# A change to a kernel

A Trainium2 kernel in Tile. Each change is traced through the code before it is run; then its result is given, and at the end why.

## The inputs

From the reference program:

~~~python
D_MODEL = 1024
BATCH = 1
SEQ = 1024
DEPTH = 2
DEC_BATCH = 8
DEC_SEQ = 16
PAST_LEN = 256
CHUNK = 64
HEAD_DIM = 64
N_HEADS_A = 8
BAND_CHUNKS = 8
BAND_PAST = BAND_CHUNKS * CHUNK
MAX_REL = 128
N_HEADS_B = 4
WIDTH_A = N_HEADS_A * HEAD_DIM
WIDTH_B = N_HEADS_B * 2 * HEAD_DIM
ATTN_IN = 3 * WIDTH_A + 3 * WIDTH_B
ATTN_OUT = WIDTH_A + WIDTH_B
CONV_WIDTH = 3
D_FF = -(-8 * D_MODEL // (3 * 256)) * 256
ROPE_THETA = 10000.0
EPS = 1e-6
Q_BLOCK = 128
NEG = -1e30
N_ATTN_LAYERS = (DEPTH + 1) // 2
N_CONV_LAYERS = DEPTH // 2
kernel_name = "chunk_stream_hybrid_band_diff_conv"
_drawn_inputs = setup_inputs
def setup_inputs(seed: int = 0) -> dict:
    key = jax.random.key(seed)
    ks = jax.random.split(key, 32)
    f = jnp.float32
    a_past = min(BAND_PAST, PAST_LEN)
    nrm = lambda k, shape, scale: jax.random.normal(k, shape, f) * scale
    return {
        'x_prompt': nrm(ks[0], (BATCH, SEQ, D_MODEL), 1.0),
        'x_sample': nrm(ks[1], (DEC_BATCH, DEC_SEQ, D_MODEL), 1.0),
        'cache_a_k': nrm(ks[2], (N_ATTN_LAYERS, DEC_BATCH, a_past, N_HEADS_A, HEAD_DIM), 1.0),
        'cache_a_v': nrm(ks[3], (N_ATTN_LAYERS, DEC_BATCH, a_past, N_HEADS_A, HEAD_DIM), 1.0),
        'cache_b_k': nrm(ks[4], (N_ATTN_LAYERS, DEC_BATCH, PAST_LEN, N_HEADS_B, 2, HEAD_DIM), 1.0),
        'cache_b_v': nrm(ks[5], (N_ATTN_LAYERS, DEC_BATCH, PAST_LEN, N_HEADS_B, 2 * HEAD_DIM), 1.0),
        'state_conv': nrm(ks[6], (N_CONV_LAYERS, DEC_BATCH, CONV_WIDTH - 1, D_MODEL), 1.0),
        'norm_mix': 1.0 + nrm(ks[7], (DEPTH, D_MODEL), 0.02),
        'norm_ffn': 1.0 + nrm(ks[8], (DEPTH, D_MODEL), 0.02),
        'norm_final': 1.0 + nrm(ks[9], (D_MODEL,), 0.02),
        'w_attn_in': nrm(ks[10], (N_ATTN_LAYERS, D_MODEL, ATTN_IN), D_MODEL ** -0.5),
        'w_attn_out': nrm(ks[11], (N_ATTN_LAYERS, ATTN_OUT, D_MODEL), ATTN_OUT ** -0.5),
        'rel_bias': nrm(ks[12], (N_ATTN_LAYERS, N_HEADS_A, 2 * MAX_REL + 1), 0.1),
        'lambda_q1': nrm(ks[13], (N_ATTN_LAYERS, HEAD_DIM), 0.1),
        'lambda_k1': nrm(ks[14], (N_ATTN_LAYERS, HEAD_DIM), 0.1),
        'lambda_q2': nrm(ks[15], (N_ATTN_LAYERS, HEAD_DIM), 0.1),
        'lambda_k2': nrm(ks[16], (N_ATTN_LAYERS, HEAD_DIM), 0.1),
        'subln_g': 1.0 + nrm(ks[17], (N_ATTN_LAYERS, 2 * HEAD_DIM), 0.02),
        'w_conv_in': nrm(ks[18], (N_CONV_LAYERS, D_MODEL, 3 * D_MODEL), D_MODEL ** -0.5),
        'conv_w': nrm(ks[19], (N_CONV_LAYERS, CONV_WIDTH, D_MODEL), CONV_WIDTH ** -0.5),
        'w_conv_out': nrm(ks[20], (N_CONV_LAYERS, D_MODEL, D_MODEL), D_MODEL ** -0.5),
        'w_ffn_gate': nrm(ks[21], (DEPTH, D_MODEL, D_FF), D_MODEL ** -0.5),
        'w_ffn_up': nrm(ks[22], (DEPTH, D_MODEL, D_FF), D_MODEL ** -0.5),
        'w_ffn_down': nrm(ks[23], (DEPTH, D_FF, D_MODEL), D_FF ** -0.5),
    }
def setup_inputs(seed=0):
    import zlib
    import numpy as np
    out = dict(_drawn_inputs(seed))
    spreads = {}
    factors = {'norm_ffn': 2.728, 'norm_final': 2.846, 'rel_bias': 7.019, 'subln_g': 3.652}
    for name, (base, spread) in spreads.items():
        noise = np.random.default_rng([zlib.crc32(name.encode()), seed]).standard_normal(out[name].shape)
        drawn = base * np.exp(spread * noise) if base else spread * noise
        out[name] = __import__('jax').numpy.asarray(drawn.astype(out[name].dtype))
    for name, factor in factors.items():
        out[name] = (out[name] * factor).astype(out[name].dtype)
    return out
~~~

## The kernel

This version passes the check below. Parts that the changes do not touch are left out, as marked.

~~~python
import heapq
import math
from contextlib import ExitStack
import numpy as np
import concourse.bass as bass
import concourse.tile as tile
from concourse import mybir
from concourse.masks import make_identity
F32 = mybir.dt.float32
F32R = mybir.dt.float32r
I32 = mybir.dt.int32
AF = mybir.ActivationFunctionType
# ... lines 13 to 15 left out
P = 128
D = 1024
SEQ = 1024
DB, DS = 8, 16
NS = DB * DS
T = SEQ + NS
NB = 3
BLK = T // NB
KT = D // P
FF = 2816
FT = FF // P
PAST = 256
HD = 64
NHA, NHB = 8, 4
# ... lines 30 to 46 stand in the diff
ETAG = {"sq": "ot", "ssq": "se", "diag": "pT", "rb": "rb"}
TURN = 6
RBUFS = {"st": 6, "k": 2, "q": 2, "v": 4, "pT": 2, "ot": 2, "kc": 1, "vc": 1, "se": 3, "os": 2, "ks": 1, "qbd": 2, "vn": 1,
         "smask": 1, "bmask": 1, "rb": 3}
GBUFS = ({"bias": 2, "sb": 1, "e": 9}, {"tab": 2, "e": 5})
class Loom:
    def __init__(self):
        self.now, self.n, self.heap = 0, 0, []
    def spawn(self, gen, wait=0):
        self.n += 1
        heapq.heappush(self.heap, (self.now + wait, self.n, gen))
    def step(self):
        self.now += 1
        while self.heap and self.heap[0][0] <= self.now:
            at, n, gen = heapq.heappop(self.heap)
            wait = next(gen, None)
            if wait is not None:
                heapq.heappush(self.heap, (at + wait, n, gen))
    def drain(self):
        while self.heap:
            self.step()
class Banks:
    def __init__(self, tc, name, bufs):
        self.tc, self.name, self.bufs = tc, name, bufs
    def __enter__(self):
        self.stack = ExitStack().__enter__()
        self.pools = {t: self.stack.enter_context(self.tc.tile_pool(name=f"{self.name}{t}", bufs=n, space=PSUM, reuse_waits="tile")) for t, n in self.bufs.items()}
# ... lines 74 to 76 left out
    def tile(self, shape, dt, tag, name):
        return self.pools[tag].tile(shape, dt, tag=tag, name=name)
class K:
# ... lines 80 to 83 left out
        self.cp = pool("const", 1)
# ... lines 85 to 87 left out
        self.late = []
    def tmp(self, name, shape, dt=F32, bufs=2):
        self.n += 1
        return self.tp.tile(list(shape), dt, tag=name, name=f"{name}_{self.n}", bufs=bufs)
    def get(self, tag, name, shape, dt=F32):
        self.n += 1
        pool, bufs = (self.rp, RBUFS[tag]) if tag in RBUFS else (self.gp, self.gbufs[tag])
# ... lines 95 to 97 left out
    def early(self, name, dt=F32):
        return self.get(ETAG[name], name, (P, BLK), dt)
    def psum(self, pp, tag, shape=(P, BLK)):
        self.n += 1
        return pp.tile(list(shape), F32, tag=tag, name=f"ps_{tag}_{self.n}")
    def consts(self):
        nc, i, cp = self.nc, self.i, self.cp
        self.ident = cp.tile([P, P], F32, name="ident")
# ... lines 106 to 114 left out
    def weights(self, src):
        nc = self.nc
        self.n += 1
        n = self.n
        raw = self.wp.tile([P, 8, P], F32, tag="wr", name=f"wr_{n}", bufs=2)
        nc.sync.dma_start(raw, src)
        hi = self.wp.tile([P, 8, P], F32R, tag="wh", name=f"wh_{n}", bufs=self.wbufs)
        lo = self.wp.tile([P, 8, P], F32R, tag="wl", name=f"wl_{n}", bufs=self.wbufs)
        nc.scalar.copy(hi, raw)
        nc.vector.tensor_tensor(lo, raw, hi.bitcast(F32), ALU.subtract)
        return hi, lo
    def mm3(self, ps, pairs, step=None):
        nc = self.nc
        n = len(pairs)
        for j, (wh, wl, xh, xl) in enumerate(pairs):
            nc.tensor.matmul(ps, wh, xh, start=(j == 0), stop=False)
            nc.tensor.matmul(ps, wh, xl, start=False, stop=False)
            nc.tensor.matmul(ps, wl, xh, start=False, stop=(j == n - 1))
            if step is not None:
                step()
        self.tick()
    def tick(self):
        for late in self.late:
            late[0] -= 1
        due = [late for late in self.late if late[0] <= 0]
        self.late = [late for late in self.late if late[0] > 0]
        for late in due:
            late[1]()
    def product(self, ps, w, h, c, step=None):
        self.mm3(ps, [(w[0][:, k, :], w[1][:, k, :], h[k][0][:, c], h[k][1][:, c]) for k in range(KT)], step)
    def begin_norm(self, gi, htile, pp, tag, tmp=None, early=False):
        return {"gi": gi, "h": [None] * KT, "rb": [None] * NB, "acc": [None] * NB, "new": htile, "pp": pp, "tag": tag, "tmp": tmp or self.small, "early": early}
    def norm_tile(self, st, m, b, xb):
        nc = self.nc
        c = slice(b * BLK, (b + 1) * BLK)
        if st["new"] is not None:
            if st["h"][m] is None:
                st["h"][m] = (st["new"]("hh"), st["new"]("hl"))
            hi, lo = st["h"][m]
            gs = self.g[:, st["gi"], m:m + 1]
            if st["early"] and m % 2:
                nc.gpsimd.tensor_scalar(hi[:, c], xb, gs, 1.0, ALU.mult, ALU.mult)
            else:
                nc.scalar.activation(hi[:, c], xb, AF.Copy, scale=gs)
            nc.vector.scalar_tensor_tensor(lo[:, c], xb, gs, hi[:, c].bitcast(F32), ALU.mult, ALU.subtract)
        if not st["early"]:
            self.norm_sum(st, m, b, xb)
    def norm_sum(self, st, m, b, xb):
        nc = self.nc
        tp = st["tmp"]
        sq = tp("sq")
        nc.scalar.activation(sq, xb, AF.Square)
        if st["new"] is None:
            nc.scalar.activation(xb, xb, AF.Copy, scale=self.g[:, st["gi"], m:m + 1])
        if st["acc"][b] is None:
            st["acc"][b] = sq
        else:
            acc = tp("ssq")
            eng = nc.vector if (st["early"] and m > 2) or (st["new"] is None and (m % 2 or m > 5)) else nc.gpsimd
            eng.tensor_tensor(acc, st["acc"][b], sq, ALU.add)
            st["acc"][b] = acc
# ... lines 176 to 183 stand in the diff
                rest = self.norm_end(st, b)
                while self.late:
                    self.late.pop(0)[1]()
                rest()
    def norm_end(self, st, b):
        tp = st["tmp"]
        ps = self.sums(st["pp"], st["tag"], st["acc"][b])
        r = self.rstd(ps[:, :3], D, *[self.tmp(t, (P, 3)) for t in "vty"])
        dg = self.diagonals(r, tp)
        def rest():
            q = self.spread(st["pp"], st["tag"], dg)
            rb = st["rb"][b] = tp("rb")
            self.nc.scalar.copy(rb, q)
            if "then" in st:
                st["then"](b, q, rb)
        return rest
    def sums(self, pp, tag, sq):
        ps = self.psum(pp, tag)
        for j in range(3):
            self.nc.tensor.matmul(ps[:, j:j + 1], sq[:, j * P:(j + 1) * P], self.ones[:, 0:1], start=True, stop=True)
        return ps
    def rstd(self, sums, width, v, t, y):
# ... lines 206 to 209 left out
        for _ in range(3):
# ... lines 211 to 214 left out
    def diagonals(self, r, tp):
        nc = self.nc
        parts = self.tmp("rp", (P, 2, 3), F32R)
        nc.vector.tensor_copy(parts[:, 0], r)
        nc.vector.tensor_tensor(parts[:, 1], r, parts[:, 0].bitcast(F32), ALU.subtract)
        out = []
        for p in range(2):
            dg = tp("diag", F32R)
            for j in range(3):
                c, by = slice(j * P, (j + 1) * P), parts[:, p, j:j + 1].bitcast(F32)
                if p == 0:
                    nc.scalar.activation(dg[:, c], self.ident, AF.Copy, scale=by)
                else:
                    nc.gpsimd.tensor_scalar(dg[:, c], self.ident, by, 1.0, ALU.mult, ALU.mult)
            out.append(dg)
        return out
    def spread(self, pp, tag, dg):
        ps = self.psum(pp, tag)
        for p in range(2):
            self.nc.tensor.matmul(ps, self.onesr, dg[p], start=(p == 0), stop=(p == 1))
        return ps
    def accumulate(self, pp, x, y, wsrc, step=None, banks="g"):
        nc = self.nc
        nk = len(y)
        per = 8 // nk
        cut = [slice(b * BLK, (b + 1) * BLK) for b in range(NB)]
        for mg in range(KT // per):
            w = self.weights(wsrc[mg])
            for m in range(mg * per, (mg + 1) * per):
                for b in range(NB):
                    mm = m % per
                    ps = self.psum(pp, banks[(m * NB + b) % len(banks)], (P, 512))[:, :BLK]
                    self.mm3(ps, [(w[0][:, mm * nk + k, :], w[1][:, mm * nk + k, :], y[k][0][:, cut[b]], y[k][1][:, cut[b]]) for k in range(nk)], step)
                    nc.vector.tensor_tensor(x[m][:, cut[b]], ps, x[m][:, cut[b]], ALU.add)
    def lam(self):
        nc, i, cp = self.nc, self.i, self.cp
# ... lines 251 to 269 left out
        gs = cp.tile([P, 1], F32, name="subls")
# ... lines 271 to 283 left out
    def project(self, pp, st, g, ft, loom, order, w, banks=""):
# ... lines 285 to 288 left out
        for n, (kind, b) in enumerate(order):
# ... lines 290 to 294 left out
            rb = st["rb"][b]
# ... lines 296 to 314 left out
            hi = self.get("st", "zh", (P, BLK), F32R)
            lo = self.get("st", "zl", (P, BLK), F32R)
            by = 0.125 if kind == 0 else 1.0
# ... lines 318 to 328 left out
                    nc.gpsimd.tensor_scalar(u["ks"], zs, 1.0, 1.0, ALU.mult, ALU.mult)
# ... lines 330 to 344 left out
    def out_k(self, g, ft, b, z, np_):
        nc, o = self.nc, self.o
        first = SEQ - 512 if g == 0 else 0
# ... lines 348 to 351 left out
    def out_v(self, g, ft, b, z):
        nc, o = self.nc, self.o
        first = SEQ - 512 if g == 0 else 0
# ... lines 355 to 386 left out
        ks = self.get("k", "k", (P, SEQ), F32R)
# ... lines 388 to 476 left out
        first = 4 * gr
# ... lines 478 to 516 left out
    def values_b(self, pp, loom, v, tiles, h, p):
# ... lines 518 to 520 left out
        def out(kp, both):
            order = (2 * kp, 2 * kp + 1) if kp < p else (2 * kp + 1, 2 * kp)
# ... lines 523 to 543 left out
    def sample(self, pp, loom, g, ft, u):
# ... lines 545 to 552 left out
        for half in range(2):
# ... lines 554 to 558 left out
            new, old = (0, P) if half == 0 else (PAST, 0)
            nc.tensor.matmul(ps[:, new:new + P], qb[:, half * P:(half + 1) * P], u["ks"], start=True, stop=True)
# ... lines 561 to 605 left out
    def subln(self, pp, h):
        nc = self.nc
        for b in range(NB):
# ... lines 609 to 611 left out
            sq = self.get("st", "osq", (P, BLK))
# ... lines 613 to 616 left out
            dg = self.diagonals(r, self.stage)
# ... lines 618 to 621 left out
    def attention(self, c):
# ... lines 623 to 626 left out
        self.od = [qk(f"o{g}", T) for g in range(2)]
        self.on = qk("on", T)
# ... lines 629 to 631 left out
        pool = lambda st_, name, **kw: st_.enter_context(tc.tile_pool(name=name, bufs=1, reuse_waits="tile", **kw))
# ... lines 633 to 635 left out
        pp = right.enter_context(Banks(tc, "ps1", {"g": 2, "s": 3, "t": 2, "v": 1}))
# ... lines 637 to 639 left out
        def new(name):
            self.n += 1
            return hp.tile([P, T], F32R, tag="h", name=f"{name}_{self.n}", bufs=2 * KT)
        st = self.begin_norm(0, new, pp, "t", self.early, early=True)
        self.gp, self.gbufs = pool(group, "attn1", side="right"), GBUFS[1]
        w0 = {}
        for b in range(NB):
            if b < 2:
                w0[1 + b] = self.weights(i["w_in"][12 + 4 * (1 + b)])
            xs = []
# ... lines 650 to 668 left out
        for g in (1, 0):
            for ft in range(4):
                order = plain
                if g == 1 and ft == 0:
                    order = [(kind, b) for b in range(NB) for kind in (1, 2)] + plain[3:6]
# ... lines 674 to 685 left out
        self.xp = pool(c, "x")
        x = [self.xtile(f"x{m}") for m in range(KT)]
        self.yp = pool(c, "y")
        def heads(src, which):
            out = []
            for h in which:
                hi, lo = self.yslot("oh"), self.yslot("ol")
                for b in range(NB):
                    cc = slice(b * BLK, (b + 1) * BLK)
                    t = self.get("st", "o", (P, BLK))
                    nc.sync.dma_start(t, src[h][:, cc])
                    nc.scalar.copy(hi[:, cc], t)
                    nc.vector.tensor_tensor(lo[:, cc], t, hi[:, cc].bitcast(F32), ALU.subtract)
                out.append((hi, lo))
            return out
        y0 = heads(self.on, (0, 1))
        for m in range(KT):
# ... lines 703 to 716 stand in the diff
    def yslot(self, name, dt=F32R):
        self.n += 1
        return self.yp.tile([P, T], dt, tag="y", name=f"{name}_{self.n}", bufs=NY)
    def take(self, name):
        assert self.free, "no slot is free"
        which = self.free.pop(0)
# ... lines 723 to 728 stand in the diff
            self.free.append(s[1])
# ... lines 730 to 738 stand in the diff
        self.turn[name] = self.turn.get(name, 0) + 1
        t = self.bits[at // 3][:, at % 3 * BLK:(at % 3 + 1) * BLK]
        return t if dt == F32R else t.bitcast(F32)
    def piece(self, tag="r", dt=F32, bufs=RAWS):
        self.n += 1
        return self.wp.tile([P, 4, P], dt, tag=tag, name=f"{tag}_{self.n}", bufs=bufs)
# ... lines 745 to 747 left out
        return t
    def part(self, raw):
        hi, lo = self.piece("h", F32R, PARTS), self.piece("l", F32R, PARTS)
        self.halve(hi, lo, raw)
        return hi, lo
# ... lines 753 to 760 stand in the diff
                return None
            st["t"][p, z] = (self.take(f"t{p}h"), self.take(f"t{p}l"))
        return [s[0].rearrange("p (k c) -> p k c", k=2) for s in st["t"][p, z]]
    def sides(self, st, x, j):
        nc = self.nc
        z, kk = j // 2, j % 2
        x1, x2 = x[j], x[j + 4]
# ... lines 768 to 829 stand in the diff
            t = self.piece()
            nc.vector.tensor_tensor(t, x_, y, ALU.add)
            return t
# ... lines 833 to 916 stand in the diff
                xp = xi[:, :W]
# ... lines 918 to 962 stand in the diff
        self.nc.sync.dma_start(raw, self.yd[f])
        self.halve(hi[0], lo[0], raw)
        return hi, lo
# ... lines 966 to 986 stand in the diff
            ys = [self.load_y(f) for f in range(f0, f0 + nk)]
            f0 += nk
            self.pairs(pp, x, ys, wsrc[c], st if c == len(chunks) - 1 else None)
    def down_last(self, pp, x, wsrc, chunks):
        nc, o = self.nc, self.o
        f0 = 0
        for c, nk in enumerate(chunks[:-1]):
            self.pairs(pp, x, [self.load_y(f) for f in range(f0, f0 + nk)], wsrc[c])
            f0 += nk
        nk = chunks[-1]
        ys = [self.load_y(f) for f in range(f0, f0 + nk)]
        w = {}
        for j in range(KT // 2):
            hi, lo = (self.take(n)[0][:, :2 * nk * P].rearrange("p (k c) -> p k c", c=P) for n in ("wh", "wl"))
            for z in range(2):
                w[j + 4 * z] = part = hi[:, z * nk:(z + 1) * nk, :], lo[:, z * nk:(z + 1) * nk, :]
                self.halve(*part, self.raw(wsrc[-1][j, z]))
        self.bits = [self.take("bits")[0] for _ in range(5)]
        self.turn = {}
        st = self.begin_norm(4, None, pp, "n")
        def final(b, q, rb):
            for m in (5, 0, 6, 1, 7, 2, 3, 4):
# ... lines 1009 to 1013 left out
                nc.sync.dma_start(o["yT"][m][:, b * BLK:(b + 1) * BLK], xb)
        st["then"] = final
        for b in range(NB):
            c = slice(b * BLK, (b + 1) * BLK)
            for m in range(KT):
                ps = self.psum(pp, "g", (P, 512))[:, :BLK]
                self.mm3(ps, [(w[m][0][:, k, :], w[m][1][:, k, :], ys[k][0][0][:, c], ys[k][1][0][:, c]) for k in range(nk)])
                nc.vector.tensor_tensor(x[m][:, c], ps, x[m][:, c], ALU.add)
                self.norm_tile(st, m, b, x[m][:, c])
    def run(self):
# ... lines 1024 to 1026 left out
        self.yd = self.dp.tile([FT, P, T], F32, name="yd")
        self.xd = self.dp.tile([KT, P, T], F32, name="xd")
        x, y = self.attention(c)
        with ExitStack() as c:
            pool = lambda name, **kw: c.enter_context(tc.tile_pool(name=name, bufs=1, side="right", reuse_waits="tile", **kw))
            self.wp = pool("w2")
            self.bp = pool("blk")
            self.hp = pool("h2")
            pp = c.enter_context(Banks(tc, "ps2", {"g": 6, "n": 2}))
# ... lines 1036 to 1054 stand in the diff
    cat = np.concatenate
    d = {}
    x = cat([a["x_prompt"].reshape(SEQ, D), a["x_sample"].reshape(NS, D)], 0)
    d["xT"] = c(x.T).reshape(KT, P, T)
    col = lambda v: v.reshape(KT, P).T
    d["gains"] = c(np.stack([col(a["norm_mix"][0]), col(a["norm_ffn"][0]), col(a["norm_mix"][1]), col(a["norm_ffn"][1]), col(a["norm_final"])], 1))
    d["convw"] = c(np.stack([col(a["conv_w"][0, j]) for j in range(3)], 1))
    w = a["w_attn_in"][0]
    d["w_in"] = c(w.reshape(KT, P, 24, P).transpose(2, 1, 0, 3))
    def acc(wm, nk):
        k = wm.shape[0] // P
        per = 8 // nk
        z = wm.reshape(k // nk, nk, P, KT // per, per, P)
        return c(z.transpose(0, 3, 2, 4, 1, 5)).reshape(k // nk, KT // per, P, 8, P)
    d["w_ao"] = acc(a["w_attn_out"][0], 2)
    def paired(wm, f0, nk):
# ... lines 1071 to 1084 stand in the diff
        return tab[:, np.clip(off + np.arange(nq)[:, None] - np.arange(nk)[None, :], -128, 128) + 128]
    d["bias_p"] = c(rel(512, P, 640))
    old, new = rel(PAST, DS, PAST), rel(0, DS, DS)
    rows = lambda z: z.reshape(4, 1, 2, DS, -1).repeat(4, 1).reshape(4, P, -1)
    old, new = rows(old), rows(np.tile(new, (1, 1, DB)))
    d["bias_s"] = c(cat([new[:, :, :P], old, new[:, :, :P]], 2))
    off = np.where(np.arange(P)[:, None] // 32 == np.arange(P)[None, :] // DS, 0.0, NEG).astype(np.float32)
    m = np.full((P, P), NEG, np.float32)
    sm = [m.copy(), m.copy()]
# ... lines 1094 to 1098 left out
    par = (np.arange(P) // DS) % 2
    d["parity"] = c(np.stack([1 - par, par], 1).astype(np.float32))
    pos = cat([np.arange(SEQ), np.tile(PAST + np.arange(DS), DB)]).astype(np.float32)
# ... lines 1102 to 1108 left out
    cv = [a["cache_a_v"][0].reshape(2, 4, 2, P, 4, P), a["cache_b_v"][0].reshape(2, 4, 2, P, 4, P)]
# ... lines 1110 to 1117 left out
def results(r):
    c = np.ascontiguousarray
    y = r["yT"].reshape(D, T).T
    kT = lambda z, n: c(z.reshape(512, n).T)
    return (
        c(y[:SEQ]).reshape(1, SEQ, D), c(y[SEQ:]).reshape(DB, DS, D),
        kT(r["akp"], 512).reshape(1, 1, 512, NHA, HD), kT(r["avp"], 512).reshape(1, 1, 512, NHA, HD),
        kT(r["bkp"], SEQ).reshape(1, 1, SEQ, NHB, 2, HD), kT(r["bvp"], SEQ).reshape(1, 1, SEQ, NHB, 2 * HD),
        c(r["cp"].reshape(D, 2).T).reshape(1, 1, 2, D),
        kT(r["aks"], NS).reshape(1, DB, DS, NHA, HD), kT(r["avs"], NS).reshape(1, DB, DS, NHA, HD),
        kT(r["bks"], NS).reshape(1, DB, DS, NHB, 2, HD), kT(r["bvs"], NS).reshape(1, DB, DS, NHB, 2 * HD),
        c(r["cs"].reshape(D, DB, 2).transpose(1, 2, 0)).reshape(1, DB, 2, D),
    )
def kernel(**inputs):
    import concourse.bacc as _bacc
    import concourse.tile as _tile
    from concourse.bass_utils import run_bass_kernel_spmd as _run
    d = layouts(inputs)
    nc = _bacc.Bacc("TRN2", target_bir_lowering=False, num_devices=1, dynamic_dma_scratch_size=1024)
    arrays, i, o = {}, {}, {}
    for name, a in d.items():
        arrays[f"in_{name}"] = a
# ... lines 1140 to 1146 stand in the diff
            K(ctx, tc, i, o).run()
    r = _run(nc, [arrays], core_ids=[0])
    return results({name: r.results[0][f"out_{name}"] for name in OUTS})
~~~

## The check

Each version is built for the chip and then run in the instruction-level simulator with its race detector on. The run must end, and the outputs must be finite and agree with the reference within bounds. A version can fail by a data race, a semaphore race, a deadlock, NaN or inf, wrong values, a read of memory that it has not written, or a refusal by the build. The simulator fills memory that was never written with NaN and refuses most reads of bytes that still belong to an earlier tile. Tile gives a tile its slot at its first write; tiles of one tag take their slots in the order in which the code first writes them, while other ready work may be reordered; a deadlock over slots is found when the kernel is built.

## Change 1, to the kernel above

~~~diff
--- before.py
+++ after.py
@@ -30,17 +30,18 @@
 EPS = 1e-6
 NEG = -1e30
 LAM_INIT = 0.8 - 0.6 * math.exp(-0.0)
-NY = 8
+NY = 11
 HALF = T // 2
 SUB = HALF // 2
-DOWN = (2, 8, 8, 4)
-COUT = (2, 2, 4)
+DOWN = ((2, 6, 8, 6), (2, 8, 8, 4))
+COUT = (2, 6)
 RAWS, PARTS, ZBUFS = 5, 5, 3
-NT = 20
+NT = 17
 XW = SEQ + 2 + DB * (DS + 2)
 PACE = 4.25
 LAG = 8
-SUMS = 5
+SUMS = 6
+SPREAD = 15
 DLAG = 16
 SLAG = 10
 NLAG = 15
@@ -176,8 +177,6 @@
         if m == KT - 1:
             if st["early"]:
                 self.norm_end(st, b)()
-            elif st["new"] is not None:
-                self.late.append([SUMS, lambda: self.late.append([1, self.norm_end(st, b)])])
             elif b < NB - 1:
                 self.late.append([2, lambda: self.late.append([3, self.norm_end(st, b)])])
             else:
@@ -703,14 +702,13 @@
             nc.sync.dma_start(x[m], i["xT"][m])
         y1 = heads(self.on, (2, 3))
         self.accumulate(pp, x, y0, i["w_ao"][2], step=loom.step)
-        y0 = heads(self.od[0], (0, 1))
+        y = heads(self.od[0], (0, 1))
         self.accumulate(pp, x, y1, i["w_ao"][3], step=loom.step)
         loom.drain()
-        y1 = heads(self.od[0], (2, 3))
-        self.accumulate(pp, x, y0, i["w_ao"][0], banks="gs")
+        y += heads(self.od[0], (2, 3))
         group.close()
         right.close()
-        return x, y1
+        return x, y
     def xtile(self, name):
         self.n += 1
         return self.xp.tile([P, XW], F32, tag="x", name=f"{name}_{self.n}", bufs=KT)[:, :T]
@@ -723,6 +721,8 @@
         if which == "y":
             return self.yslot(name), which
         self.n += 1
+        if which == "x":
+            return self.xp.tile([P, XW], F32R, tag="x", name=f"{name}_{self.n}", bufs=KT)[:, :T], which
         return self.hp.tile([P, T], F32R, tag="t", name=f"{name}_{self.n}", bufs=NT), which
     def give(self, *slots):
         for s in slots:
@@ -730,9 +730,9 @@
     def wide(self, tag, name, dt=F32):
         self.n += 1
         return self.bp.tile([P, 2, SUB], dt, tag=tag, name=f"{name}_{self.n}", bufs=ZBUFS)
-    def row(self, name):
+    def row(self, name, dt=F32):
         self.n += 1
-        return self.bp.tile([P, T], F32, tag="rb", name=f"{name}_{self.n}", bufs=3)
+        return self.bp.tile([P, T], dt, tag="rb", name=f"{name}_{self.n}", bufs=3)
     def small(self, name, dt=F32):
         n = {"sq": 4, "ssq": 4, "rb": 3, "diag": 2}[name]
         at = {"sq": 0, "ssq": 4, "rb": 8, "diag": 12}[name] + self.turn.get(name, 0) % n
@@ -753,8 +753,8 @@
     def halve(self, hi, lo, raw):
         self.nc.scalar.copy(hi, raw)
         self.nc.vector.tensor_tensor(lo, raw, hi.bitcast(F32), ALU.subtract)
-    def begin_sides(self, gi, pp, spill):
-        return {"gi": gi, "pp": pp, "t": {}, "late": [], "ssq": None, "spill": spill, "v": {}}
+    def begin_sides(self, gi, pp, first, spill=False):
+        return {"gi": gi, "pp": pp, "t": {}, "ssq": None, "first": first, "spill": spill, "split": None, "rest": None}
     def side(self, st, p, z, need=False):
         if (p, z) not in st["t"]:
             if len(self.free) < 2 and not need:
@@ -768,62 +768,78 @@
         a, b, c, d = x1[:, :HALF], x1[:, HALF:], x2[:, :HALF], x2[:, HALF:]
         g1, g2, n2 = self.g[:, st["gi"], j:j + 1], self.g[:, st["gi"], j + 4:j + 5], self.gn[:, st["gi"], j + 4:j + 5]
         at = lambda p: [t[:, kk, :] for t in self.side(st, p, z, True)]
-        (h2, l2), (h1, l1), (h4, l4) = at("t2"), at("t1"), at("t4")
         flat = lambda tag, name: self.wide(tag, name).rearrange("p h c -> p (h c)")
-        v = flat("zg", "v")
-        nc.scalar.activation(v, b, AF.Copy, scale=g1)
+        r = {}
         def mix(out, x_, g, y):
             nc.vector.scalar_tensor_tensor(out, x_, g, y, ALU.mult, ALU.subtract)
             return out
-        r1 = mix(flat("zu", "r1"), a, g1, v)
-        r2 = mix(flat("zg", "r2"), d, n2, r1)
-        r4 = mix(flat("zu", "r4"), c, n2, r2)
-        for hi, lo, r in ((h2, l2, r2), (h1, l1, r1), (h4, l4, r4)):
-            self.halve(hi, lo, r)
+        def vee(name):
+            r[name] = flat("zg", "v")
+            nc.scalar.activation(r[name], b, AF.Copy, scale=g1)
+        def one():
+            r["r1"] = mix(flat("zu", "r1"), a, g1, r["v"])
+        def two():
+            r["r2"] = mix(flat("zg", "r2"), d, n2, r["r1"])
+        def four():
+            r["r4"] = mix(flat("zu", "r4"), c, n2, r["r2"])
+        def halve(p, name):
+            self.halve(*at(p), r[name])
         def plain(p, src, g):
             hi, lo = at(p)
             nc.scalar.activation(hi, src, AF.Copy, scale=g)
             mix(lo, src, g, hi.bitcast(F32))
         def third():
-            hi, lo = at("t3")
-            self.halve(hi, lo, mix(flat("zu", "r3"), d, g2, v))
+            vee("v3")
+            r["r3"] = mix(flat("zu", "r3"), d, g2, r["v3"])
+            halve("t3", "r3")
+        now = [lambda: vee("v"), one, two, lambda: halve("t2", "r2"), lambda: halve("t1", "r1"), four, lambda: halve("t4", "r4")]
+        for p in ("t2", "t1", "t4"):
+            self.side(st, p, z, True)
+        then = []
         for p, do in (("b11", lambda: plain("b11", a, g1)), ("b21", lambda: plain("b21", c, g2)), ("t3", third), ("b22", lambda: plain("b22", d, g2))):
             if self.side(st, p, z) is not None:
-                do()
+                now.append(do)
             else:
-                st["late"].append(do)
-        for xm in (x1, x2):
-            first = st["ssq"] is None
-            if first:
-                st["ssq"] = self.row("ssq")
-            for h in range(2):
-                cs = slice(h * HALF, (h + 1) * HALF)
-                if first:
-                    nc.scalar.activation(st["ssq"][:, cs], xm[:, cs], AF.Square)
-                else:
-                    sq = flat("zu", "sq")
-                    nc.scalar.activation(sq, xm[:, cs], AF.Square)
-                    nc.gpsimd.tensor_tensor(st["ssq"][:, cs], st["ssq"][:, cs], sq, ALU.add)
+                then.append((p, do))
+        square = [lambda xm=xm: self.square(st, xm) for xm in (x1, x2)]
         if st["spill"]:
-            for m, xm in ((j, x1), (j + 4, x2)):
-                st["late"].append(lambda m=m, xm=xm: nc.sync.dma_start(self.xd[m], xm))
-    def end_sides(self, st):
-        nc = self.nc
-        for do in st["late"]:
-            do()
-        rb = st["rb"] = self.row("rb")
+            square += [lambda m=m, xm=xm: nc.sync.dma_start(self.xd[m], xm) for m, xm in ((j, x1), (j + 4, x2))]
+        return now, then, square
+    def square(self, st, xm):
+        nc = self.nc
+        if st["ssq"] is None:
+            st["ssq"] = self.row("ssq")
+            nc.scalar.activation(st["ssq"], xm, AF.Square)
+        else:
+            sq = self.row("sq")
+            nc.scalar.activation(sq, xm, AF.Square)
+            nc.vector.tensor_tensor(st["ssq"], st["ssq"], sq, ALU.add)
+    def roots(self, st):
+        nc = self.nc
         def sums():
             ps = self.psum(st["pp"], "n")
             for j in range(9):
                 nc.tensor.matmul(ps[:, j:j + 1], st["ssq"][:, j * P:(j + 1) * P], self.ones[:, 0:1], start=True, stop=True)
             r = self.rstd(ps[:, :9], D, *[self.tmp(t + "9", (P, 9)) for t in "vty"])
-            self.late.append([3, lambda: spread(r)])
-        def spread(r):
+            parts = self.tmp("rp9", (P, 2, 9), F32R)
+            nc.vector.tensor_copy(parts[:, 0], r)
+            nc.vector.tensor_tensor(parts[:, 1], r, parts[:, 0].bitcast(F32), ALU.subtract)
+            dg = [self.row("diag", F32R) for _ in range(2)]
+            for j in range(9):
+                c = slice(j * P, (j + 1) * P)
+                nc.scalar.activation(dg[0][:, c], self.ident, AF.Copy, scale=parts[:, 0, j:j + 1].bitcast(F32))
+                nc.gpsimd.tensor_scalar(dg[1][:, c], self.ident, parts[:, 1, j:j + 1].bitcast(F32), 1.0, ALU.mult, ALU.mult)
+            self.late.append([SPREAD - SUMS, lambda: spread(dg)])
+        def spread(dg):
+            rb = st["rb"] = self.row("rb")
             for b in range(NB):
-                dg = self.diagonals(r[:, 3 * b:3 * b + 3], lambda name, dt: self.wide("zu", name, dt).rearrange("p h c -> p (h c)")[:, :BLK])
-                nc.scalar.copy(rb[:, b * BLK:(b + 1) * BLK], self.spread(st["pp"], "n", dg))
-        self.late.append([2, sums])
-    def unit(self, pp, st, w1, w2, sink, last=False):
+                c = slice(b * BLK, (b + 1) * BLK)
+                nc.scalar.copy(rb[:, c], self.spread(st["pp"], "n", [t[:, c] for t in dg]))
+            for do in st["rest"]:
+                do(rb)
+        self.late.append([SUMS, sums])
+    ORDER = (("s2", "t2", "b"), ("s1", "t1", "c"), ("a11", "b11", "a"), ("a12", "b21", "a"), ("s3", "t3", "b"), ("a22", "t4", "b"), ("s4", "b22", "c"))
+    def left_sides(self, w1, w2):
         nc = self.nc
         quad = lambda w, h: self.raw(w[:, 4 * h:4 * h + 4, :])
         def add(x_, y):
@@ -833,84 +849,107 @@
         a11, a21, a22 = quad(w1, 0), quad(w2, 0), quad(w2, 1)
         s1 = add(a21, a22)
         s3 = add(a11, a21)
+        split = {"s1": self.part(s1)}
         s2 = add(s3, a22)
-        split = {"s1": self.part(s1)}
+        split["s2"] = self.part(s2)
+        split["a11"] = self.part(a11)
         a12 = quad(w1, 1)
-        split["a11"] = self.part(a11)
         s4 = add(s2, a12)
-        split["s2"] = self.part(s2)
         raws = {"a12": a12, "s3": s3, "a22": a22, "s4": s4}
-        order = (("s2", "t2", "b"), ("s1", "t1", "c"), ("a11", "b11", "a"), ("a12", "b21", "a"), ("s3", "t3", "b"), ("a22", "t4", "b"), ("s4", "b22", "c"))
         for n in range(PARTS):
-            if order[n][0] in raws:
-                split[order[n][0]] = self.part(raws[order[n][0]])
-        zone = {}
-        zg, zu = [None, None], [None, None]
+            wn = self.ORDER[n][0]
+            if wn in raws:
+                split[wn] = self.part(raws[wn])
+        return split, raws
+    def unit(self, pp, st, weights, by, end, last=False):
+        nc = self.nc
+        first = "rb" not in st
+        if st["split"] is not None:
+            split, raws = st["split"]
+            st["split"] = None
+        else:
+            split, raws = self.left_sides(*weights)
+        order = self.ORDER
+        zone, zg, zu = {}, [None, None], [None, None]
+        tail = lambda s: slice(HALF + s * SUB, HALF + (s + 1) * SUB)
+        vt = nc.vector
+        neg = lambda t, z: vt.scalar_tensor_tensor(t, z, -1.0, t, ALU.mult, ALU.subtract)
+        def products(n, s, ks):
+            wn, p, zn = order[n]
+            w = split[wn]
+            new = (zn, s) not in zone
+            if new:
+                zone[zn, s] = self.psum(pp, "g", (P, 512))[:, :SUB]
+            ps = zone[zn, s]
+            for k in ks:
+                hi, lo = (t[:, k % 2, s * SUB:(s + 1) * SUB] for t in self.side(st, p, k // 2))
+                nc.tensor.matmul(ps, w[0][:, k, :], hi, start=(new and k == 0), stop=False, skip_group_check=True)
+                nc.tensor.matmul(ps, w[0][:, k, :], lo, start=False, stop=False, skip_group_check=True)
+                nc.tensor.matmul(ps, w[1][:, k, :], hi, start=False, stop=(k == 3), skip_group_check=True)
+        if first:
+            for n in range(3):
+                for s in range(2):
+                    products(n, s, range(2 if n == 2 else 3))
         for n, (wn, p, zn) in enumerate(order):
-            w = split[wn]
             for s in range(2):
-                new = (zn, s) not in zone
-                if new:
-                    zone[zn, s] = self.psum(pp, "g", (P, 512))[:, :SUB]
+                products(n, s, range(4) if not first or n > 2 else range(2 if n == 2 else 3, 4))
                 ps = zone[zn, s]
-                for k in range(4):
-                    hi, lo = (t[:, k % 2, s * SUB:(s + 1) * SUB] for t in self.side(st, p, k // 2))
-                    nc.tensor.matmul(ps, w[0][:, k, :], hi, start=(new and k == 0), stop=False, skip_group_check=True)
-                    nc.tensor.matmul(ps, w[0][:, k, :], lo, start=False, stop=False, skip_group_check=True)
-                    nc.tensor.matmul(ps, w[1][:, k, :], hi, start=False, stop=(k == 3), skip_group_check=True)
                 self.tick()
-                vt, neg = nc.vector, lambda t, z: nc.vector.scalar_tensor_tensor(t, z, -1.0, t, ALU.mult, ALU.subtract)
                 if n == 2:
                     g, u = zg[s], zu[s] = self.wide("zg", "g"), self.wide("zu", "u")
                     nc.scalar.copy(u[:, 0], ps)
                     vt.tensor_tensor(g[:, 1], zone["b", s], u[:, 0], ALU.add)
                 elif n == 3:
-                    sink("first", s, zg[s], zu[s], ps)
+                    if first:
+                        nc.scalar.copy(zg[s][:, 0], ps)
+                    else:
+                        vt.tensor_tensor(zg[s][:, 0], ps, by()[0][:, self.head(s)], ALU.mult)
                 elif n == 4:
                     u = zu[s]
                     vt.tensor_tensor(u[:, 1], ps, u[:, 0], ALU.add)
                     neg(u[:, 1], zone["c", s])
                 elif n == 5:
                     neg(zu[s][:, 0], ps)
-                    sink("second", s, zg[s], zu[s], ps)
+                    if not first:
+                        nc.gpsimd.tensor_tensor(zu[s], zu[s], self.cols(by()[1], s), ALU.mult)
                 elif n == 6:
-                    g = zg[s]
+                    g, u = zg[s], zu[s]
                     vt.tensor_tensor(g[:, 1], ps, g[:, 1], ALU.add)
-                    sink("end", s, zg[s], zu[s], ps)
+                    if not first:
+                        nc.gpsimd.tensor_tensor(g[:, 1], g[:, 1], by()[0][:, tail(s)], ALU.mult)
+                        end(s, g, u)
             if last:
                 for z in range(2):
                     self.give(*st["t"].pop((p, z)))
             if n + PARTS < len(order):
                 ahead = order[n + PARTS][0]
                 split[ahead] = self.part(raws[ahead])
+        if first:
+            def rest(s, rb):
+                nc.vector.tensor_tensor(zg[s], zg[s], self.cols(rb, s), ALU.mult)
+                nc.gpsimd.tensor_tensor(zu[s], zu[s], self.cols(rb, s), ALU.mult)
+                end(s, zg[s], zu[s])
+            st["rest"] = [lambda rb, s=s: rest(s, rb) for s in range(2)]
+            st["rb"] = None
     def cols(self, t, s):
         return t.rearrange("p (h c) -> p h c", h=2)[:, :, s * SUB:(s + 1) * SUB]
     def head(self, s):
         return slice(s * SUB, (s + 1) * SUB)
-    def gates(self, pp, li, st):
-        nc, i = self.nc, self.i
-        rb = st["rb"]
+    def gates(self, pp, weights, st):
+        nc = self.nc
         for f in range(FT):
-            def sink(step, s, g, u, ps):
-                tail = slice(HALF + s * SUB, HALF + (s + 1) * SUB)
-                if step == "first":
-                    nc.vector.tensor_tensor(g[:, 0], ps, rb[:, self.head(s)], ALU.mult)
-                elif step == "second":
-                    nc.gpsimd.tensor_tensor(u, u, self.cols(rb, s), ALU.mult)
-                else:
-                    nc.gpsimd.tensor_tensor(g[:, 1], g[:, 1], rb[:, tail], ALU.mult)
-                    nc.scalar.activation(g, g, AF.Silu)
-                    nc.vector.tensor_tensor(g, g, u, ALU.mult)
-                    nc.sync.dma_start(self.cols(self.yd[f], s), g)
-            self.unit(pp, st, i["w_gu"][li, f, 0], i["w_gu"][li, f, 1], sink, f == FT - 1)
+            def end(s, g, u, f=f):
+                nc.scalar.activation(g, g, AF.Silu)
+                nc.vector.tensor_tensor(g, g, u, ALU.mult)
+                nc.sync.dma_start(self.cols(self.yd[f], s), g)
+            self.unit(pp, st, weights(f), lambda: (st["rb"],) * 2, end, f == FT - 1)
     def conv(self, pp, st):
         nc, i, o = self.nc, self.i, self.o
         W = SEQ + 2
-        rb = st["rb"]
         tok = lambda z: z.rearrange("p (b t) -> p b t", t=DS)
         SW = DS + 2
         for j in range(KT // 2):
-            cv = []
+            cv = {}
             for f in (2 * j, 2 * j + 1):
                 self.n += 1
                 xi = self.xp.tile([P, XW], F32, tag="x", name=f"xi_{self.n}", bufs=KT)
@@ -918,45 +957,33 @@
                 xs = xi[:, W:].rearrange("p (b t) -> p b t", t=SW)
                 nc.gpsimd.memset(xp[:, 0:2], 0.0)
                 nc.sync.dma_start(xs[:, :, 0:2], i["cstate"][f])
-                def sink(step, s, g, u, ps):
-                    tail = slice(HALF + s * SUB, HALF + (s + 1) * SUB)
-                    if step == "first":
-                        nc.vector.tensor_tensor(g[:, 0], ps, rb[:, self.head(s)], ALU.mult)
-                    elif step == "second":
-                        nc.gpsimd.tensor_tensor(u, u, self.cols(rb, s), ALU.mult)
-                    else:
-                        nc.gpsimd.tensor_tensor(g[:, 1], g[:, 1], rb[:, tail], ALU.mult)
-                        a = 2 + s * SUB
-                        nc.vector.tensor_tensor(xp[:, a:a + SUB], g[:, 0], u[:, 0], ALU.mult)
-                        n = min(SUB, SEQ - HALF - s * SUB)
-                        a += HALF
-                        nc.vector.tensor_tensor(xp[:, a:a + n], g[:, 1, :n], u[:, 1, :n], ALU.mult)
-                        if n < SUB:
-                            nc.vector.tensor_tensor(xs[:, :, 2:], tok(g[:, 1, n:]), tok(u[:, 1, n:]), ALU.mult)
-                self.unit(pp, st, i["w_cin"][8 + f], i["w_cin"][16 + f], sink)
-                nc.sync.dma_start(o["cp"][f], xp[:, SEQ:SEQ + 2])
-                nc.sync.dma_start(o["cs"][f], xs[:, :, DS:DS + 2])
-                v = self.xtile("cv")
-                vs = tok(v[:, SEQ:])
-                tap = [self.cw[:, t, f:f + 1] for t in range(3)]
-                nc.gpsimd.tensor_scalar(v[:, :SEQ], xp[:, 2:], tap[2], 1.0, ALU.mult, ALU.mult)
-                nc.gpsimd.tensor_scalar(vs, xs[:, :, 2:], tap[2], 1.0, ALU.mult, ALU.mult)
-                for t in (1, 0):
-                    nc.vector.scalar_tensor_tensor(v[:, :SEQ], xp[:, t:t + SEQ], tap[t], v[:, :SEQ], ALU.mult, ALU.add)
-                    nc.vector.scalar_tensor_tensor(vs, xs[:, :, t:t + DS], tap[t], vs, ALU.mult, ALU.add)
-                nc.gpsimd.tensor_tensor(v, v, rb, ALU.mult)
-                cv.append(v)
-            def gate(step, s, g, u, ps):
-                tail = slice(HALF + s * SUB, HALF + (s + 1) * SUB)
-                if step == "first":
-                    nc.vector.tensor_tensor(g[:, 0], ps, cv[0][:, self.head(s)], ALU.mult)
-                elif step == "second":
-                    nc.gpsimd.tensor_tensor(u, u, self.cols(cv[1], s), ALU.mult)
-                    nc.sync.dma_start(self.cols(self.yd[2 * j + 1], s), u)
-                else:
-                    nc.gpsimd.tensor_tensor(g[:, 1], g[:, 1], cv[0][:, tail], ALU.mult)
-                    nc.sync.dma_start(self.cols(self.yd[2 * j], s), g)
-            self.unit(pp, st, i["w_cin"][2 * j], i["w_cin"][2 * j + 1], gate, j == KT // 2 - 1)
+                def end(s, g, u, xp=xp, xs=xs, f=f, cv=cv):
+                    a = 2 + s * SUB
+                    nc.vector.tensor_tensor(xp[:, a:a + SUB], g[:, 0], u[:, 0], ALU.mult)
+                    n = min(SUB, SEQ - HALF - s * SUB)
+                    a += HALF
+                    nc.vector.tensor_tensor(xp[:, a:a + n], g[:, 1, :n], u[:, 1, :n], ALU.mult)
+                    if n < SUB:
+                        nc.vector.tensor_tensor(xs[:, :, 2:], tok(g[:, 1, n:]), tok(u[:, 1, n:]), ALU.mult)
+                    if s == 0:
+                        return
+                    nc.sync.dma_start(o["cp"][f], xp[:, SEQ:SEQ + 2])
+                    nc.sync.dma_start(o["cs"][f], xs[:, :, DS:DS + 2])
+                    v = self.xtile("cv")
+                    vs = tok(v[:, SEQ:])
+                    tap = [self.cw[:, t, f:f + 1] for t in range(3)]
+                    nc.gpsimd.tensor_scalar(v[:, :SEQ], xp[:, 2:], tap[2], 1.0, ALU.mult, ALU.mult)
+                    nc.gpsimd.tensor_scalar(vs, xs[:, :, 2:], tap[2], 1.0, ALU.mult, ALU.mult)
+                    for t in (1, 0):
+                        nc.vector.scalar_tensor_tensor(v[:, :SEQ], xp[:, t:t + SEQ], tap[t], v[:, :SEQ], ALU.mult, ALU.add)
+                        nc.vector.scalar_tensor_tensor(vs, xs[:, :, t:t + DS], tap[t], vs, ALU.mult, ALU.add)
+                    nc.gpsimd.tensor_tensor(v, v, st["rb"], ALU.mult)
+                    cv[f] = v
+                self.unit(pp, st, (i["w_cin"][8 + f], i["w_cin"][16 + f]), lambda: (st["rb"],) * 2, end)
+            def gate(s, g, u, j=j):
+                nc.sync.dma_start(self.cols(self.yd[2 * j], s), g)
+                nc.sync.dma_start(self.cols(self.yd[2 * j + 1], s), u)
+            self.unit(pp, st, (i["w_cin"][2 * j], i["w_cin"][2 * j + 1]), lambda: (cv[2 * j], cv[2 * j + 1]), gate, j == KT // 2 - 1)
     def load_y(self, f):
         hi, lo = self.take("yh"), self.take("yl")
         raw = self.row("y")
@@ -966,21 +993,60 @@
     def pairs(self, pp, x, ys, wsrc, st=None):
         nc = self.nc
         nk = len(ys)
+        todo, then, squares = [], [], []
         for j in range(KT // 2):
             w = [self.part(self.raw(wsrc[j, q])) for q in range(nk // 2)]
-            for z, m in enumerate((j, j + 4)):
-                for b in range(NB):
-                    c = slice(b * BLK, (b + 1) * BLK)
-                    ps = self.psum(pp, "g", (P, 512))[:, :BLK]
-                    at = lambda k: divmod(z * nk + k, 4)
-                    self.mm3(ps, [(w[at(k)[0]][0][:, at(k)[1], :], w[at(k)[0]][1][:, at(k)[1], :], ys[k][0][0][:, c], ys[k][1][0][:, c]) for k in range(nk)])
-                    nc.vector.tensor_tensor(x[m][:, c], ps, x[m][:, c], ALU.add)
+            groups = [(z, b, self.psum(pp, "g", (P, 512))[:, :BLK]) for z in range(2) for b in range(NB)]
+            def products(z, b, ps, ks):
+                c = slice(b * BLK, (b + 1) * BLK)
+                for k in ks:
+                    q, e = divmod(z * nk + k, 4)
+                    nc.tensor.matmul(ps, w[q][0][:, e, :], ys[k][0][0][:, c], start=(k == 0), stop=False, skip_group_check=True)
+                    nc.tensor.matmul(ps, w[q][0][:, e, :], ys[k][1][0][:, c], start=False, stop=False, skip_group_check=True)
+                    nc.tensor.matmul(ps, w[q][1][:, e, :], ys[k][0][0][:, c], start=False, stop=(k == nk - 1), skip_group_check=True)
+            early = nk - 1 if st is not None and j == 0 else 0
+            if early:
+                for g in groups:
+                    products(*g, range(early))
+            for n, (z, b, ps) in enumerate(groups):
+                products(z, b, ps, range(early, nk))
+                self.tick()
+                c = slice(b * BLK, (b + 1) * BLK)
+                xm = x[j + 4 * z][:, c]
+                nc.vector.tensor_tensor(xm, ps, xm, ALU.add)
+                for _ in range(-(-len(todo) // (6 - n))):
+                    todo.pop(0)()
             if st is not None:
-                self.sides(st, x, j)
+                if j == KT // 2 - 1:
+                    st["split"] = self.left_sides(*st["first"])
+                now, late, square = self.sides(st, x, j)
+                if st["spill"] and j < 2:
+                    self.free += ["x", "x"]
+                squares.append(square)
+                todo = now + (squares.pop(0) if j or st["spill"] else [])
+                then.append(late)
+        for do in todo:
+            do()
         for y in ys:
             self.give(*y)
         if st is not None:
-            self.end_sides(st)
+            names = [p for p, _ in then[-1]]
+            for p in names:
+                for late in then:
+                    for q, do in late:
+                        if q == p:
+                            do()
+            for square in squares:
+                for do in square:
+                    do()
+            self.roots(st)
+    def fetch_x(self):
+        self.free = [t for t in self.free if t != "x"]
+        x = [self.xtile("x") for m in range(KT)]
+        for j in range(KT // 2):
+            for m in (j, j + 4):
+                self.nc.sync.dma_start(x[m], self.xd[m])
+        return x
     def down(self, pp, x, wsrc, chunks, st):
         f0 = 0
         for c, nk in enumerate(chunks):
@@ -1036,19 +1102,19 @@
             self.free = ["t"] * NT + ["y"] * (NY - 2 * len(y))
             self.cw = self.cp.tile([P, 3, KT], F32, name="convw")
             nc.sync.dma_start(self.cw, i["convw"])
-            st = self.begin_sides(1, pp, False)
+            gu = lambda li: lambda f: (i["w_gu"][li, f, 0], i["w_gu"][li, f, 1])
+            st = self.begin_sides(1, pp, gu(0)(0))
             self.pairs(pp, x, [((hi, "y"), (lo, "y")) for hi, lo in y], i["w_aol"], st)
-            self.gates(pp, 0, st)
-            st = self.begin_sides(2, pp, True)
-            self.down(pp, x, i["w_down"][0], DOWN, st)
+            self.gates(pp, gu(0), st)
+            st = self.begin_sides(2, pp, (i["w_cin"][8], i["w_cin"][16]), True)
+            self.down(pp, x, i["w_down"][0], DOWN[0], st)
             self.conv(pp, st)
-            x = [self.xtile("x") for m in range(KT)]
-            for m in range(KT):
-                nc.sync.dma_start(x[m], self.xd[m])
-            st = self.begin_sides(3, pp, False)
+            x = self.fetch_x()
+            st = self.begin_sides(3, pp, gu(1)(0), True)
             self.down(pp, x, i["w_cout"], COUT, st)
-            self.gates(pp, 1, st)
-            self.down_last(pp, x, i["w_down"][1], DOWN)
+            self.gates(pp, gu(1), st)
+            x = self.fetch_x()
+            self.down_last(pp, x, i["w_down"][1], DOWN[1])
 def layouts(inp):
     a = {k: np.asarray(v) for k, v in inp.items()}
     c = np.ascontiguousarray
@@ -1071,14 +1137,14 @@
         z = wm[f0 * P:(f0 + nk) * P].reshape(nk, P, 2, 4, P)
         return c(z.transpose(3, 2, 0, 1, 4).reshape(4, nk // 2, 4, P, P).transpose(0, 1, 3, 2, 4))
     starts = lambda cs: [(sum(cs[:n]), nk) for n, nk in enumerate(cs)]
-    d["w_aol"] = paired(a["w_attn_out"][0], 2, 2)
+    d["w_aol"] = paired(a["w_attn_out"][0], 0, 4)
     for n, (f0, nk) in enumerate(starts(COUT)):
         d[f"w_cout{n}"] = paired(a["w_conv_out"][0], f0, nk)
     d["w_cin"] = c(a["w_conv_in"][0].reshape(KT, P, 24, P).transpose(2, 1, 0, 3))
     gu = np.stack([a["w_ffn_gate"], a["w_ffn_up"]], 1)
     d["w_gu"] = c(gu.reshape(2, 2, KT, P, FT, P).transpose(0, 4, 1, 3, 2, 5))
-    for n, (f0, nk) in enumerate(starts(DOWN)):
-        for l in range(2):
+    for l in range(2):
+        for n, (f0, nk) in enumerate(starts(DOWN[l])):
             d[f"w_down{l}{n}"] = paired(a["w_ffn_down"][l], f0, nk)
     tab = a["rel_bias"][0]
     def rel(off, nq, nk):
@@ -1140,7 +1206,7 @@
         i[name] = nc.dram_tensor(f"in_{name}", a.shape, mybir.dt.from_np(a.dtype), kind="ExternalInput").ap()
     for name, shape in OUTS.items():
         o[name] = nc.dram_tensor(f"out_{name}", shape, F32, kind="ExternalOutput").ap()
-    i["w_down"] = [[i[f"w_down{l}{n}"] for n in range(len(DOWN))] for l in range(2)]
+    i["w_down"] = [[i[f"w_down{l}{n}"] for n in range(len(DOWN[l]))] for l in range(2)]
     i["w_cout"] = [i[f"w_cout{n}"] for n in range(len(COUT))]
     with _tile.TileContext(nc) as tc:
         with ExitStack() as ctx:
~~~

### Trace

1. The hunks, in order.
- Constants: `NY` 8→11, `NT` 20→17, `DOWN` per layer, `COUT = (2, 6)`, `SUMS = 6`, `SPREAD = 15`.
- `norm_sum`: one `elif` removed.
- `attention`: returns four head pairs; one `accumulate` removed.
- `take`: new kind "x", an F32R tile of tag "x".
- `row`: takes a dtype; tag "rb", 3 slots.
- `begin_sides`, `sides`: work returned as closures; `third` recomputes `v`.
- `square`, `roots`: "ssq", "sq", "diag", "rb", all of tag "rb".
- `left_sides`, `unit`: weight splits made ahead; the first unit defers the `rb` scaling; PSUM "g", tags "zg", "zu".
- `gates`, `conv`: `end` closures.
- `pairs`: six "g" tiles per `j`; "x" enters `free`.
- `fetch_x`, `run`, `layouts`: second spill and reload of `xd`; weight layouts.

2. Space and weights. `NY + NT` stays 28 tiles of [P, T]. `y` holds 8 "y" slots, and `NY - 2 * len(y)` is 3. `paired(..., 0, 4)` covers row tiles 0–3, matching the four head pairs of `self.od[0]`. Each `DOWN` sums to 22 = `FT`, and `COUT` to 8. The pools now grow during attention by three "y" slots; that total cannot be formed from the printed lines.

3. `free` in the first `pairs`. Start: 17 "t" + 3 "y" = 20. At j=0, `t2, t1, t4` take 6 and the four optional sides take 8, leaving 6. At j=2 the three needed sides take those 6 (3 "t", 3 "y"); the four optional ones go to `then`. After `give(*y)` 8 are free, and the late closures take all 8. The assert holds. The new "y" tiles replace `ys`, whose readers are all written earlier.

4. `free` in `down` with spill. After `gates`, 28 are free. The last chunk has nk=6 and takes 12, leaving 16. j=0 takes 14, leaving 2, plus two "x" gives 4. j=1 adds two, giving 6. j=2 takes 6, four of them "x". Do those slots exist? `x[0], x[4]` are last read by the j=0 `now` and `square` closures, run during j=1; `x[1], x[5]` during j=2; j=0 and j=1 have empty `late` lists. The j=2 halves run during j=3, after those releases, so four slots are available.

5. Tag "x" in `conv`. Four slots stay with the sides. Per `j`, `xi`, `xi`, `cv`, `cv` need at most four. For f=0, `rest` fires at tick 15. The first unit has 14 ticks, so it fires at n=0, s=0 of the second unit. `xi1` is written before `cv0`: three live, then `xi0` is free. Four suffice.

6. `st["rb"]` timing. `roots` queues `sums` at 6; at tick 6 `late[1]()` appends `[9, spread]` after the list is rebuilt, so it fires at tick 15. The first unit has by then set `st["rest"]`, and `spread` sets `st["rb"]` before the second unit calls `by()` at n=3. No `None` reaches an operand.

7. Tag "rb", 3 slots. After the squares, "ssq" is live and "sq" tiles rotate. In `sums`, `dg[0]` and `dg[1]` take the other two. In `spread`, `rb` needs a slot: "ssq" has its last read in the nine matmuls of tick 6, so it is released. `load_y` raws come after the `rb` readers. This holds whether the slot comes from the free pool or by rotation: the third allocation before `rb` is an "sq", long released.

8. Tags "zg" and "zu", 3 slots each. The first unit holds two of each until `rest`, which is written at tick 15; the second unit allocates at n=2, later. In `sides`: `v` (zg), `r1` (zu), `r2` (zg), `r4` (zu), `v3` (zg), `r3` (zu); each has its readers in the same closure list, and none waits on a later write.

9. PSUM "g", 6 banks, in `pairs`. Six tiles per `j`, each with `start=(k == 0)` once. With `early = nk - 1` all six groups are open in separate banks. Tile j+1 waits for the add of tile j, which is written among `todo` closures that depend on no later matmul. In the first unit, zones b, c, a × 2 are six banks; `new` is true only in the first pass, where k=0 starts the group, and the second pass continues with k=3 (or 2, 3). The Trainium skill, "PSUM — Partial Sum Buffer", states that the last-matmul flag has no effect, so continued accumulation is sound.

10. Tags "h", "l" (5) and "r" (5) at j=3. `w` for j=3 holds nk/2 parts (2 or 3). `left_sides` is written after all j=3 matmuls and makes five parts: s1, s2, a11, a12, s3. They wait only for those matmuls. Raws: a11, a21, a22, s1, s3 fill five slots. `part(s1)` releases s1; a21 is released after s3; s2 takes one. `a12` follows `part(a11)`, and `s4` needs one more. Under rotation: s2 (6th) would replace a11, whose reader `part(a11)` is written after `s2`'s add. Its `hi` and `lo` tiles are first written after those of `part(s2)`, in tags "h" and "l", and those need s2, which would be a cycle. The old order also had s2 as the sixth allocation with `part(a11)` written after it, though ahead of `part(s2)`, and it built, which does not rule out rotation; slots likely come from the free pool. Live at `s4`: a22, s3, s2, a12 plus s4 = 5.

11. Does the first unit's TensorE order deadlock? Its early passes need sides z=0 and z=1 with kk=0 (k=2), then k=3 from j=3's `now`. At n=2, k=2 needs `b11` z=1, written in the late closures after `give`. All are written before the unit. Late closures read `x[2], x[3], x[6], x[7]`, still live, since tag "x" has no further allocation before them. Each side has both kk halves written: j=3 finds `len(self.free) < 2`, so its four also go to `then`.

12. Spill correctness. Each `x[m]` is stored after its final add of the last chunk. The second spill overwrites `xd` after the `fetch_x` loads, tracked on a pool tile. In `fetch_x`, the "x" sides were given at the last unit and are filtered from `free`. Afterwards `free` holds 12 − 8 + 4 + 24 − … : the 28 "t"/"y" slots, as the totals require. `down_last` needs 8 + 8 + 5 = 21; the nk=8 chunks need 16.

13. Without spill, `squares` lags by one: j=0 none, j=1 pops square 0, and the remainder runs at the end; all eight tiles are summed. Dtype: "diag" is F32R, written by ScalarE and GpSimd in SBUF as in `diagonals`. An F32R tile shares tag "x" with F32 tiles of equal size. The `gate` and `by` lambdas use the current `j` and `cv`; `cv[0]` is set at tick 15, before the third unit.

14. Weighing. No printed line yields a certain fault. The riskiest new access is the "x"-tag side tile written during j=3, closed by `todo = now + (squares.pop(0) if j or st["spill"] else [])`, which releases four `x` tiles earlier. Remaining risks are SBUF space during attention from `NY = 11` and a slot cycle found at build. The forecast is a pass.

Verdict before the run: it passes the check (chance of passing: 66 in 100).

### Result

The version passed the check. It also gave the right result on a Trainium2 chip.

## Why change 1 passed

A near version deadlocked:

~~~text
DeadlockException: Deadlock detected!
Tile r_2085_9028 (needed by I-9029, InstTensorTensor from kernel.py::847) is waiting for a slot of tag 'r' of pool 'w2' (bufs=5); all of that tag's slots are held by r_2078_9014, r_2079_9016, r_2080_9018, r_2081_9020, r_2082_9022.
If the tiles on a line above must be live at the same time, raise bufs= for their tag or give some of them another tag.
  line 1211, in kernel: with _tile.TileContext(nc) as tc:
~~~

From that version to this one:

~~~diff
--- before.py
+++ after.py
@@ -848,9 +848,9 @@
             return t
         a11, a21, a22 = quad(w1, 0), quad(w2, 0), quad(w2, 1)
+        s1 = add(a21, a22)
         s3 = add(a11, a21)
+        split = {"s1": self.part(s1)}
         s2 = add(s3, a22)
-        split = {"s2": self.part(s2)}
-        s1 = add(a21, a22)
-        split["s1"] = self.part(s1)
+        split["s2"] = self.part(s2)
         split["a11"] = self.part(a11)
         a12 = quad(w1, 1)
~~~

The tightest place is tag "r" in `left_sides`: `RAWS` gives 5 slots for eight tiles. The rule comes from the message and the check: a tile needs a free slot at its first write, and tiles of one tag are first written in code order.

In the near version `a11`, `a21`, `a22`, `s3`, `s2` fill the slots, likely `r_2078` to `r_2082`. `self.part(s2)` uses the next two numbers, so `r_2085` is likely `s1 = add(a21, a22)`. No holder can be released:
- `a21` and `a22` are inputs of that add.
- `s2` waits for `s4`, a later "r" tile.
- `a11` and `s3` wait for their `part`, whose "h" and "l" tiles are written after `self.part(s1)`.

The build finds the cycle, so no program reaches a chip.

The same add stands in the passing version, protected by its position: `s1 = add(a21, a22)` is the fourth tile and `s3 = add(a11, a21)` the fifth. That add is the last read of `a21`, and `self.part(s1)` frees `s1`, so `s2` finds a slot. `self.part(a11)` frees another. At `s4` the live tiles are `a22`, `s3`, `s2`, `a12`, `s4`: exactly five.

The trace in hindsight. Step 10 decided it: its count of "r" slots is right, although step 14 ranked the "x" sides as riskiest. Step 10 took free-pool allocation from the old order having built; the message's "all of that tag's slots are held" agrees.

Step 13 is false in "the remainder runs at the end": j=2 pops square 1, which runs during j=3; j=3 pops square 2; only square 3 is left for the final loop.

Step 11 is false in "tag "x" has no further allocation before them": with spill, `sides` at j=2 takes four "x" tiles, which are first written during j=3, before the late closures. `x[2]`, `x[3]`, `x[6]`, `x[7]` stay live because a tile is released only after its last reader, and the four "x" tiles of the sides use the slots of `x[0]`, `x[4]`, `x[1]`, `x[5]`.

Step 7's remark on rotation covers only the tile `rb`: under rotation the third "sq" would need the slot of the live "ssq", so this tag also relies on the free pool.

Step 12 left its sum unfinished: 12 − 8 + 24 = 28, with the 4 "x" entries filtered out.

Step 2 rested on left-out lines for space. The build settles that doubt and the slot-cycle doubt.

To carry over. When a change reorders adds whose inputs and outputs share one pool tag, count the live tiles at each first write. Check that a holder can be released by work that does not wait, directly or through another tag's write order, on the tile asking for the slot.
